# A change to a kernel

A Trainium2 kernel in raw Bass. Each change is traced through the code before it is run; then its result is given, and at the end why.

## The inputs

From the reference program:

~~~python
D_MODEL = 1024
BATCH = 1
SEQ = 128
DEPTH = 2
DEC_BATCH = 1
DEC_SEQ = 512
PAST_LEN = 128
GRID_W = 64
N_HEADS = 8
N_KV = 2
HEAD_DIM = 64
GQA = N_HEADS // N_KV
WINDOW = 128
BLOCK = 128
ATT_SCALE = HEAD_DIM ** -0.5
ROPE_BASE = 10000.0
ROPE_PAIRS = HEAD_DIM // 4
DN_HEADS = 4
DK = 128
DV = 128
DN_CONV = 5
CHUNK = 64
N_DIR = 2
ATT_Q = N_HEADS * HEAD_DIM
ATT_KV = N_KV * HEAD_DIM
DN_QK = DN_HEADS * DK
DN_V = DN_HEADS * DV
DN_CONV_CH = 2 * DN_QK + DN_V
MIX_WIDTH = ATT_Q + DN_V
IN_DIM = ATT_Q + 2 * ATT_KV + DN_CONV_CH + DN_V + 2 * N_DIR * DN_HEADS
SPLIT_POINTS = (ATT_Q, ATT_Q + ATT_KV, ATT_Q + 2 * ATT_KV, ATT_Q + 2 * ATT_KV + DN_CONV_CH,
                ATT_Q + 2 * ATT_KV + DN_CONV_CH + DN_V,
                ATT_Q + 2 * ATT_KV + DN_CONV_CH + DN_V + N_DIR * DN_HEADS)
N_EXPERTS = 16
N_GROUPS = 4
EXPERTS_PER_GROUP = N_EXPERTS // N_GROUPS
TOP_K = 2
D_FF = 512
EPS = 1e-6
kernel_name = "hybrid_swa_gdn_grouped_moe_diffusion_step"
~~~

The reference program's inputs, by name, type and shape:

~~~text
x_prompt: float32 [1, 128, 1024]
x_sample: float32 [1, 512, 1024]
cache_k: float32 [1, 2, 128, 2, 64]
cache_v: float32 [1, 2, 128, 2, 64]
state_dn: float32 [1, 2, 2, 4, 128, 128]
c: float32 [1, 1024]
c_ctx: float32 [1024]
w_ada: float32 [2, 1024, 6144]
b_ada: float32 [2, 6144]
norm_attn: float32 [2, 1024]
norm_ffn: float32 [2, 1024]
w_in: float32 [2, 1024, 2832]
conv_w: float32 [2, 5, 1536]
a_log: float32 [2, 2, 4]
dt_bias: float32 [2, 2, 4]
q_norm: float32 [2, 64]
k_norm: float32 [2, 64]
sink: float32 [2, 8]
o_norm: float32 [2, 128]
w_out: float32 [2, 1024, 1024]
router_w: float32 [1024, 16]
router_bias: float32 [16]
w_gate: float32 [2, 16, 1024, 512]
w_up: float32 [2, 16, 1024, 512]
w_down: float32 [2, 16, 512, 1024]
~~~

## The kernel

This version passes the check below. Parts that the changes do not touch are left out, as marked.

~~~python
from contextlib import ExitStack
import concourse.bass as bass
from concourse import mybir
import math
import numpy as np
ALU = mybir.AluOpType
ACT = mybir.ActivationFunctionType
AX = mybir.AxisListType
F32 = mybir.dt.float32
I32 = mybir.dt.int32
F32R = mybir.dt.float32r
P = 128
D = 1024
# ... lines 14 to 17 left out
T = NT * P
GRID_W = 64
NH, NKV, HD = 8, 2, 64
GQA = NH // NKV
NDIR, DH, DK = 2, 4, 128
# ... lines 23 to 25 left out
ATT_Q, ATT_KV = NH * HD, NKV * HD
DNV = DH * DK
# ... lines 28 to 31 left out
NE, NG, EPG = 16, 4, 4
# ... lines 33 to 38 left out
LEVELS = [16, 32]
# ... lines 40 to 45 left out
MAXC = 2 * T // P + NE - 1
ZERO = 256
# ... lines 48 to 96 left out
class Phase:
    def __init__(self, nc, ctx, name, l=0):
        self.nc, self.ctx, self.name, self.l, self.sems, self.soft = nc, ctx, name, l, [], []
    def sb(self, name, shape, dt=F32):
        return self.ctx.enter_context(self.nc.sbuf_tensor(f"{self.name}_{name}_{self.l}", shape, dt))
    def sem(self, name):
        s = self.ctx.enter_context(self.nc.semaphore(f"{self.name}_{name}_{self.l}"))
# ... lines 104 to 128 left out
class FirstRows:
    COLS, STRIP = 2048, 32
    def __init__(self, ph, G, A, bank):
        self.G, self.A, self.bank = G, A, bank
# ... lines 133 to 140 left out
    def load_small(self, eng):
        A = self.A
        eng.wait_ge(self.cleared, 2)
        for j in range(4):
            at = slice(self.STRIP * j, self.STRIP * j + 2)
            eng.dma_start(self.bias[at, :], A.b_ada[0:1, j * 512:(j + 1) * 512].to_broadcast([2, 512])).then_inc(self.small_in, 16)
            if j >= 2:
                eng.dma_start(self.gains[at, :], A.norm_attn[0:1, (j - 2) * 512:(j - 1) * 512].to_broadcast([2, 512])).then_inc(self.small_in, 16)
# ... lines 149 to 227 left out
                dve.tensor_copy(G.beforeb[:, :], G.c("before"))
# ... lines 229 to 231 left out
def load_first(eng, A, G, l, queries, rows):
# ... lines 233 to 235 left out
    if rows:
        for n, dst in enumerate(G.mod_view):
            eng.dma_start(dst, A.mod_rows[l][:, n * D:(n + 1) * D].partition_broadcast(P)).then_inc(G.mod_in, 16)
def x_stats(ph, G, l, act, junk, ready):
# ... lines 240 to 246 left out
    act.activation(G.rstd[:, l, :], G.rstd[:, l, :], ACT.Ln, bias=G.eps[:, :], scale=1.0 / D).then_inc(lns, 1)
# ... lines 248 to 251 left out
        self.ph, self.G, self.A, self.l, self.which, self.hi_of, self.lo_of = ph, G, A, l, which, hi_of, lo_of
# ... lines 253 to 264 left out
        G, c, b = self.G, int(t > 0), t % self.nrow
# ... lines 266 to 288 left out
class Joined:
    def __init__(self, ph, G, A, l, R, place):
        self.G, self.A, self.l, self.R, self.place = G, A, l, R, place
# ... lines 292 to 305 left out
        act.activation(a, a, ACT.Copy, scale=self.R.gates[:, 0, t:t + 1]).then_inc(self.first, 1)
    def act_stats(self, act, t):
# ... lines 308 to 311 left out
        act.activation(r, r, ACT.Ln, bias=self.G.eps[:, :], scale=1.0 / D).then_inc(self.lns, 1)
# ... lines 313 to 315 left out
        G, a, b = self.G, self.place(t, 0), self.place(t, 1)
# ... lines 317 to 325 left out
def projection_phase(nc, l, A, G, M, before):
    QKH = NH + NKV
    NQK = 2 * DH
    with ExitStack() as ctx:
# ... lines 330 to 347 left out
        spare = M.kv[:, NT * DNV:2 * NT * DNV]
        ada = Adaln(ph, G, A, l, 0, hi_of, lo_of, spare[:, 0:2 * D].rearrange("p (a n) -> p a n", a=2), flat(cvs)[:, 0:D])
# ... lines 350 to 353 left out
        late = ph.sb("late", [P, 4, D])
# ... lines 355 to 363 left out
        def y_place(t, n):
            i = 2 * t + n
            if i < 3:
                return flat(G.qkv)[:, i * D:(i + 1) * D]
            if i == 3:
                return flat(G.qkvT)[:, KV_END:KV_END + D]
            if i < 6:
                return flat(M.qT)[:, (i - 4) * D:(i - 3) * D]
# ... lines 372 to 379 left out
        names = ("cw_in small_in ctx_in cw_turned cw_ready pads chan chan_taken conv_step conv_done silu_done rowp row_taken "
                 "w_hi w_lo tap0 chain head_sq head_ss head_ln head_rs k_rows prepped kv_out turn_p turn_a turn_v norm_sq_done ss_p norm_ln_done "
                 "rn_done normed x_ready e1 l1 ea nbexp lnb g_ready gc_p gc_read exps kt_p vt_p k_taken v_taken").split()
        s_ = {n: ph.sem(n) for n in names}
# ... lines 384 to 387 left out
        def take_turn(op, eng, n, sem, **kw):
# ... lines 389 to 392 left out
            else:
                ins = op(M.kT[:, (n - NT) * P:(n - NT + 1) * P], bank[:, 0:P], **kw)
# ... lines 395 to 408 left out
        def raw_block(n, of=ring):
# ... lines 410 to 417 left out
        with nc.Block() as block:
            @block.sync
            def _(sp):
                src = A.w_in[l:l + 1].rearrange("a (k p) n -> p (a k) n", p=P)
                for g, slices in enumerate(groups):
# ... lines 423 to 435 left out
                    if g == 1:
                        sp.dma_start(cwr[:, :], A.conv_w[l:l + 1].rearrange("a i (c p) -> (a i c) p", p=P)).then_inc(s_["cw_in"], 16)
                        sp.dma_start(gain[:, 0:NH, :], A.q_norm[l:l + 1, :].unsqueeze(1).to_broadcast([P, NH, HD])).then_inc(s_["small_in"], 16)
                        sp.dma_start(gain[:, NH:, :], A.k_norm[l:l + 1, :].unsqueeze(1).to_broadcast([P, NKV, HD])).then_inc(s_["small_in"], 16)
                        sp.dma_start(dtb[:, :], A.dt_bias[l:l + 1].rearrange("a d h -> a (d h)").to_broadcast([P, NDIR * DH])).then_inc(s_["small_in"], 16)
                        sp.dma_start(alog[:, :], A.a_log[l:l + 1].rearrange("a d h -> a (d h)").to_broadcast([P, NDIR * DH])).then_inc(s_["small_in"], 16)
# ... lines 442 to 541 left out
            def _(act):
                def take_row(r):
                    g, t = r // NT, r % NT
                    act.wait_ge(s_["rowp"], r + 1)
                    dst = [G.qkv[:, t, 0:ATT_Q], G.qkv[:, t, ATT_Q:], G.z[:, t, :]][g]
                    src = G.ps[:, 4 + r % 4, 0:dst.shape[1]]
                    if g == 0:
                        dst = dst.rearrange("p (j g d) -> p g j d", g=NKV, j=GQA)
# ... lines 550 to 552 left out
                    act.activation(dst, src, ACT.Copy).then_inc(s_["row_taken"], 1)
# ... lines 554 to 600 left out
                    if r >= 2 * NT - 2:
                        high(CB0 + r - (2 * NT - 2))
                if l == 0:
# ... lines 604 to 611 stand in the diff
                    if t >= 2:
                        act.wait_ge(s_["head_ss"], t - 1)
                    act.activation(sqh[:, t % 2, :], G.qkv[:, t, 0:QKH * HD], ACT.Square).then_inc(s_["head_sq"], 1)
# ... lines 615 to 620 left out
                for ct in range(CT):
# ... lines 622 to 636 left out
                        silu(ct - 1)
                    for n in turns_after.get(ct, ()):
                        if n % 2 == 0:
                            take_turn(act.activation, act, n, "turn_a", func=ACT.Copy)
                silu(CT - 1)
                load_ln_exp(act)
                act.wait_ge(s_["silu_done"], CT)
                square(0)
                act.wait_ge(s_["x_ready"], 1)
                act.activation(lo[:, :, :], lo[:, :, :], ACT.Exp).then_inc(s_["e1"], 1)
                act.activation(alog[:, :], alog[:, :], ACT.Exp).then_inc(s_["ea"], 1)
                act.activation(nb[:, :, :], G.ab[:, :, NDIR * DH:], ACT.Exp, scale=-1.0).then_inc(s_["nbexp"], 1)
# ... lines 649 to 659 left out
                act.activation(M.ecum[:, :, :, :], M.cum[:, :, :, :], ACT.Exp).then_inc(s_["exps"], 1)
                act.activation(M.dec[:, :, :, :], M.dec[:, :, :, :], ACT.Exp).then_inc(s_["exps"], 1)
                act.activation(M.gtot[:, :, :, :], M.gtot[:, :, :, :], ACT.Exp).then_inc(s_["exps"], 1)
# ... lines 663 to 666 left out
            def _(dve):
# ... lines 668 to 789 left out
                dve.wait_ge(s_["exps"], 3)
# ... lines 791 to 795 left out
class Units:
    STRIP, N = 32, 128
    NU = 6 * D // 512
    def __init__(self, ph, G, A, l):
        self.G, self.A, self.l = G, A, l
# ... lines 801 to 818 left out
        A = self.A
# ... lines 820 to 830 left out
        sp.dma_start(self.right, src[:, NT:KD, :]).then_inc(self.loaded, 16)
    def store(self, sp, i):
        l, u = self.todo[i]
# ... lines 834 to 843 stand in the diff
    def all_stored(self, sp):
        for i in range(2):
# ... lines 846 to 861 left out
    def products(self, pe, n):
# ... lines 863 to 873 left out
        for j in range(4):
            mm = pe.matmul(self.bank(j), self.G.c("ident")[0:rows, at:at + 1].to_broadcast([rows, self.STRIP]),
# ... lines 876 to 889 left out
def mixer_phase(nc, l, A, G, M):
    LV = len(LEVELS)
    PAIRN = NT * GQA
    FRONT = NT
    PER = (PAIRN - FRONT) // NT
    assert PAIRN == FRONT + PER * NT
    with ExitStack() as ctx:
# ... lines 897 to 903 left out
        S, pr, pT = carve(2, NDIR, DH, P), carve(NKV, 512), carve(NKV, 512)
# ... lines 905 to 910 left out
        NTb = ph.sb("NTb", [P, LV, 2, DH, HB])
# ... lines 912 to 919 left out
        names = ("chain sub par_in s_in s_zero yf_zero s_out r_p g_p kq_p t1_p xx_p yy_p t1l_p yl_p ks_p xz_p qs_p qku_p ds_p "
                 "e_done b_done bl_done nt_done qk_done x_done t1_done y_done yf_done t1l_done yo_done "
                 "z_done u2_done w_done oz_done o2_done sg_done st_done o_done inv_done "
                 "bt_out bl_out qk_out bt_in bl_in qk_in xy_in "
                 "sc_p stats exp_done norm_done pt_p pt_taken pv_p out_done").split()
        s_ = {n: ph.sem(n) for n in names}
        base_in = [ph.sem(f"base_in{g}") for g in range(3)]
        base_out = [ph.sem(f"base_out{g}") for g in range(3)]
        units = Units(ph, G, A, l)
        M.out_weights = units.out_weights
# ... lines 930 to 933 left out
        def lev(s, v, d, n=LV):
            return 2 * (n * s + v) + d + 1
# ... lines 936 to 960 left out
        with nc.Block() as block:
            @block.sync
            def _(sp):
                def front_out(s):
                    sp.wait_ge(s_["b_done"], at(s, 1))
                    for b in range(2):
                        sp.dma_start(large(A.base_b, s, b), eight_of(BtF[s % 2], b)).then_inc(s_["bt_out"], 16)
                    sp.wait_ge(s_["bl_done"], at(s, 1))
                    sp.dma_start(A.corner[s], flat(BtLF[s % 2])).then_inc(s_["bl_out"], 16)
                def base_load(s):
                    sp.wait_ge(s_["bt_out"], 32 * (s + 1))
                    sp.dma_start(V[rows_of(s), 0], small(A.base_b, s, 0)).then_inc(base_in[group(s)], 16)
                    sp.dma_start(W[rows_of(s)], small(A.base_b, s, 1)).then_inc(base_in[group(s)], 16)
                    sp.wait_ge(s_["bl_out"], 16 * (s + 1))
                def qk_store(s):
                    sp.wait_ge(s_["qk_done"], at(s, 1))
                    sp.dma_start(A.qk_table[s], QKF.rearrange("p d h n -> p (d h n)")).then_inc(s_["qk_out"], 16)
                def bt_load(s):
                    if s:
                        sp.wait_ge(s_["nt_done"], lev(s - 1, LV - 1, 1))
                    for b in range(2):
                        sp.dma_start(eight_of(Bt, b), large(A.base_b, s, b)).then_inc(s_["bt_in"], 16)
                def bl_load(s):
                    if s:
                        sp.wait_ge(s_["t1l_p"], s)
                    sp.dma_start(flat(BtL), A.corner[s]).then_inc(s_["bl_in"], 16)
# ... lines 987 to 991 left out
                def scatter(s):
                    sp.wait_ge(s_["inv_done"], group(s) + 1)
# ... lines 994 to 1008 left out
                sp.dma_start(sinks[:, :], A.sink[l:l + 1, :].to_broadcast([P, NH])).then_inc(s_["par_in"], 16)
                sp.dma_start(vctx[:, :], A.cache_v[0, l:l + 1].rearrange("a s k d -> (a s) (k d)")).then_inc(s_["par_in"], 16)
                sp.dma_start(S[:, 1], A.state_dn[0, l:l + 1].rearrange("a d h k v -> k (a d) h v")).then_inc(s_["s_in"], 16)
                units.load(sp, 0)
                units.load_small(sp)
                sp.wait_ge(G.base_zero, 32)
                front_out(0)
# ... lines 1016 to 1021 stand in the diff
                        qk_load(0)
                    if s == 2:
                        scatter(0)
# ... lines 1025 to 1055 stand in the diff
                sub = Chain(pool, s_["sub"])
                def inverses(g):
                    p = ROWS[g]
# ... lines 1059 to 1063 left out
                    sub.link(pool.tensor_copy(R[p], G.c("unit")[p].rearrange("p (r c) -> p r c", c=SB).unsqueeze(1).to_broadcast([n, 2, SB, SB])))
                    sub.link(pool.tensor_tensor(R[p, :, 1:, 0], R[p, :, 1:, 0], V[p, :, 0, 1:], ALU.subtract))
                    for j in range(1, SB - 1):
                        rest, done = SB - 1 - j, j + 1
                        part = outer[p, :, 0:rest * done].rearrange("p d (a b) -> p d a b", b=done)
                        sub.link(pool.tensor_tensor(part, V[p, :, j, j + 1:].unsqueeze(3).to_broadcast([n, 2, rest, done]),
                                                    R[p, :, j, 0:done].unsqueeze(2).to_broadcast([n, 2, rest, done]), ALU.mult))
                        sub.link(pool.tensor_tensor(R[p, :, j + 1:, 0:done], R[p, :, j + 1:, 0:done], part, ALU.subtract))
                    pool.tensor_copy(Rt[p], R[p].rearrange("p d r c -> p d c r")).then_inc(s_["inv_done"], 1)
                    pool.wait_ge(s_["inv_done"], g + 1)
                def masked(s):
                    pool.wait_ge(s_["bt_in"], 32 * (s + 1))
                    for v in range(LV):
                        for d in range(2):
                            if s:
                                pool.wait_ge(s_["t1_p"], lev(s - 1, v, d))
                            pool.tensor_tensor(NTb[:, v, d], Bt[:, d], row(G.c(f"level{LEVELS[v]}_{d}"), DH),
                                               ALU.mult).then_inc(s_["nt_done"], 1)
                def kept(s):
                    tt, st = tiles(s), 0 if s == 0 else 1
                    for d in range(2):
                        if s == 0:
                            pool.wait_ge(s_["s_zero"], 1)
                        else:
                            pool.wait_ge(s_["st_done"], at(s - 1, d))
                        if s == 1:
                            pool.wait_ge(s_["s_in"], 16)
                        pool.tensor_tensor(Sg[:, d], S[:, st, d], col(M.gtot[:, d, tt[d], :]), ALU.mult).then_inc(s_["sg_done"], 1)
# ... lines 1092 to 1099 left out
                units.clear(pool)
                pool.memset(S[:, 0], 0.0).then_inc(s_["s_zero"], 1)
                pool.memset(YF[:, :, :, :], 0.0).then_inc(s_["yf_zero"], 1)
                pool.wait_ge(units.cleared, 1)
                pool.wait_ge(s_["s_zero"], 1)
# ... lines 1105 to 1118 left out
            def _(pe):
                def scores(n):
# ... lines 1121 to 1124 left out
                    for kv in range(NKV):
                        mm = pe.matmul(G.ps[:, 4 + kv, 0:k], q(kv), M.kT[half(kv), own[0] * P:own[0] * P + k],
                                       start=True, stop=(t == 0))
                    if t:
                        for kv in range(NKV):
                            mm = pe.matmul(G.ps[:, 4 + kv, k:k + P], q(kv), M.kT[half(kv), T:T + PAST], start=False,
# ... lines 1131 to 1138 left out
                def turn(n):
                    t, j, run = pair(n)
                    pe.wait_ge(s_["norm_done"], n + 1)
                    if n:
                        pe.wait_ge(s_["out_done"], n)
                    for kv in range(NKV):
                        for i in range(len(run)):
                            tr = pe.transpose(G.ps[:, 6 + kv, i * P:(i + 1) * P], pr[:, kv, i * P:(i + 1) * P], G.c("ident"))
                    tr.then_inc(s_["pt_p"], 1)
# ... lines 1148 to 1159 left out
                def next_scores(n):
                    if n:
                        values(n - 1)
                    scores(n)
                    units.products(pe, n)
                def four(b, lhsT, rhs, sem):
                    for h in range(DH):
                        mm = pe.matmul(G.ps[:, b, h * P:(h + 1) * P], lhsT(h), rhs(h), start=True, stop=True)
                    mm.then_inc(s_[sem], 1)
# ... lines 1169 to 1178 left out
                def gram(s):
                    for d, t in enumerate(tiles(s)):
                        if s:
                            pe.wait_ge(s_["qk_done"], at(s - 1, d))
                        four(2 + d, keys(t), keys(t), "g_p")
                def decays(s):
                    for d, t in enumerate(tiles(s)):
                        if s:
                            pe.wait_ge(s_["e_done"], at(s - 1, d))
                        for h in range(DH):
                            pe.matmul(G.ps[:, d, h * P:(h + 1) * P], M.g[:, d, t, h:h + 1].to_broadcast([P, P]),
# ... lines 1190 to 1193 left out
                for s in range(FRONT):
                    for d, t in enumerate(tiles(s)):
                        pe.wait_ge(s_["bl_done"], at(s, d))
                        four(2 + d, keys(t), queries(t), "kq_p")
                    if s + 1 < FRONT:
                        decays(s + 1)
                    if s:
                        turn(s - 1)
                    if s + 1 < FRONT:
                        gram(s + 1)
                    next_scores(s)
                for s in range(NT):
                    tt, st, m = tiles(s), 0 if s == 0 else 1, FRONT + PER * s
                    kT, qT = [keys(t) for t in tt], [queries(t) for t in tt]
                    for v in range(LV):
                        for d in range(2):
                            pe.wait_ge(s_["nt_done"], lev(s, v, d))
                            if v:
                                pe.wait_ge(s_["x_done"], lev(s, v - 1, d))
                            else:
                                pe.wait_ge(s_["xy_in"], 64 * (s + 1))
                                if s:
                                    pe.wait_ge(s_["o_done"], at(s - 1, d))
# ... lines 1217 to 1224 stand in the diff
                                pe.wait_ge(s_["y_done"], lev(s, v - 1, d, LV - 1))
                            elif s:
                                pe.wait_ge(s_["st_done"], at(s - 1, d))
                            else:
                                pe.wait_ge(s_["qk_done"], at(FRONT - 1, d))
# ... lines 1230 to 1236 stand in the diff
                    for h in range(DH):
                        for d in range(2):
# ... lines 1239 to 1250 stand in the diff
                        for d in range(2):
                            mm = pe.matmul(G.ps[half(d), 3, h * HB:(h + 1) * HB], T1L[half(1 - d), h, :],
                                           YF[half(1 - d), d, h, half(1 - d)], start=True, stop=True)
                    mm.then_inc(s_["yl_p"], 1)
                    turn(m)
                    four(2, qT[0], lambda h: S[:, st, 0, h, :], "qs_p")
                    pe.wait_ge(s_["yo_done"], s + 1)
                    four(3, qT[1], lambda h: S[:, st, 1, h, :], "qs_p")
                    next_scores(m + 1)
                    for d in range(2):
                        pe.wait_ge(s_["z_done"], at(s, d))
                        four(d, lambda h: YF[:, d, h, :], lambda h: z[:, d, h, :], "xz_p")
                    for d in range(2):
                        pe.wait_ge(s_["u2_done"], at(s, d))
                        pe.wait_ge(s_["oz_done"], at(s, d))
                        four(2 + d, lambda h: M.krow[:, tt[d], h * P:(h + 1) * P], lambda h: u2[:, d, h, :], "ds_p")
                    turn(m + 1)
                    pe.wait_ge(s_["qk_in"], 16 * (s + 1))
                    for d in range(2):
                        pe.wait_ge(s_["w_done"], at(s, d))
                        four(d, lambda h: QK[:, d, h, :], lambda h: w[:, d, h, :], "qku_p")
                    next_scores(m + 2)
                turn(PAIRN - 1)
                values(PAIRN - 1)
            @block.scalar
            def _(act):
                def exps(n):
                    nk = len(pair(n)[2]) * P
                    act.wait_ge(s_["stats"], n + 1)
                    act.activation(es[:, :], sx[:, :], ACT.Exp)
                    for kv in range(NKV):
                        ins = act.activation(pr[:, kv, 0:nk], G.ps[:, 4 + kv, 0:nk], ACT.Exp, bias=nm[:, kv:kv + 1],
                                             scale=ATT_SCALE, accum_out=rsum[:, kv:kv + 1])
                    ins.then_inc(s_["exp_done"], 1)
# ... lines 1285 to 1298 left out
                for s in range(FRONT):
                    if s:
                        exps(s - 1)
                    if s + 1 < FRONT:
# ... lines 1303 to 1309 stand in the diff
                        for d in range(2):
# ... lines 1311 to 1316 stand in the diff
                    act.activation(flat(T1L[:, :, :]), G.ps[:, 2, 0:256], ACT.Copy, scale=-1.0).then_inc(s_["t1l_done"], 1)
                    take(m)
                    for d in range(2):
# ... lines 1320 to 1323 left out
                        ins.then_inc(s_["oz_done"], 1)
                    exps(m + 1)
                    for d in range(2):
# ... lines 1327 to 1333 stand in the diff
                ch = Chain(dve, s_["chain"])
                def out(n):
                    t, j, run = pair(n)
                    dve.wait_ge(s_["pv_p"], n + 1)
                    if n == FRONT:
                        dve.wait_ge(s_["bl_out"], 16 * FRONT)
                    dve.tensor_copy(M.aT[:, j, t * P:(t + 1) * P], G.ps[:, 6, 0:P]).then_inc(s_["out_done"], 1)
                def stats(n):
                    t, j, run = pair(n)
                    nk = len(run) * P
                    if n:
                        out(n - 1)
                    else:
                        dve.wait_ge(s_["par_in"], 32)
                        ch.link(dve.tensor_scalar(nsinks[:, :], sinks[:, :], -1.0, None, ALU.mult))
                    dve.wait_ge(s_["sc_p"], n + 1)
                    ch.link(dve.tensor_reduce(mx[:, :], G.ps[:, 4:6, 0:nk], AX.X, ALU.max))
                    ch.link(dve.scalar_tensor_tensor(out=nm[:, :], in0=mx[:, :], scalar=-ATT_SCALE, in1=nsink[:, j, :],
                                                     op0=ALU.mult, op1=ALU.min))
                    dve.tensor_tensor(sx[:, :], nm[:, :], sink[:, j, :], ALU.add).then_inc(s_["stats"], 1)
                def norm(n):
                    nk = len(pair(n)[2]) * P
                    units.take(dve, n)
                    dve.wait_ge(s_["exp_done"], n + 1)
                    ch.link(dve.tensor_tensor(rden[:, :], rsum[:, :], es[:, :], ALU.add))
                    ch.link(dve.reciprocal(rden[:, :], rden[:, :]))
                    for kv in range(NKV):
                        ins = dve.tensor_scalar(pr[:, kv, 0:nk], pr[:, kv, 0:nk], rden[:, kv:kv + 1], None, ALU.mult)
                    ins.then_inc(s_["norm_done"], 1)
# ... lines 1363 to 1376 left out
                for s in range(FRONT):
                    if s:
                        stats(s - 1)
# ... lines 1380 to 1382 left out
                        dve.tensor_tensor(QKF[:, d], bank(2 + d), E[:, d], ALU.mult).then_inc(s_["qk_done"], 1)
                    if s:
# ... lines 1385 to 1395 stand in the diff
                            if v:
                                dve.wait_ge(s_["x_done"], lev(s, v - 1, d))
                            dve.tensor_tensor(X[:, d], X[:, d], blocks(d, 1), ALU.subtract).then_inc(s_["x_done"], 1)
                            dve.wait_ge(s_["yy_p"], lev(s, v, d))
                            if v < LV - 1:
                                dve.tensor_tensor(Y[:, d], Y[:, d], blocks(2 + d), ALU.subtract).then_inc(s_["y_done"], 1)
                            else:
                                dve.wait_ge(s_["y_done"], lev(s, v - 1, d, LV - 1))
                                if s == 0:
                                    dve.wait_ge(s_["yf_zero"], 1)
                                for b in range(2):
                                    ins = dve.tensor_tensor(YF[half(b), d, :, half(b)], Y[half(b), d], blocks(2 + d)[half(b)],
# ... lines 1408 to 1413 stand in the diff
                    for d in range(2):
                        ins = dve.tensor_copy(YF[half(d), d, :, half(1 - d)], blocks(3)[half(d)])
                    ins.then_inc(s_["yo_done"], 1)
                    for d in range(2):
                        dve.wait_ge(s_["ks_p"], at(s, d))
# ... lines 1419 to 1421 left out
                    stats(m + 1)
# ... lines 1423 to 1425 left out
                    norm(m + 1)
                    for d in range(2):
                        dve.wait_ge(s_["ds_p"], at(s, d))
                        dve.wait_ge(s_["sg_done"], at(s, d))
                        if s == 1:
                            dve.wait_ge(s_["s_in"], 16)
                        dve.tensor_tensor(S[:, st, d], Sg[:, d], bank(2 + d), ALU.add).then_inc(s_["st_done"], 1)
                    if s == 0:
                        dve.wait_ge(s_["bt_out"], 32 * FRONT)
                        dve.wait_ge(s_["qk_out"], 16 * FRONT)
                    for d in range(2):
                        dve.wait_ge(s_["qku_p"], at(s, d))
                        if first_visit(s, d):
                            dve.wait_ge(s_["oz_done"], at(s, d))
                        else:
# ... lines 1441 to 1448 stand in the diff
    with ExitStack() as ctx:
        ph = Phase(nc, ctx, "tail", l)
# ... lines 1451 to 1453 left out
        wo, gate, tmp, gain = (G.carve(a, s) for a, s in ((KA * D, (KD - KA, D)), (KD * D, (2, D)), ((KD + 2) * D, (2, 512)), ((KD + 3) * D, (DK,))))
        rows = M.kv[:, 0:3 * D].rearrange("p (b n) -> p b n", n=D)
        sqb = M.kv[:, 0:NT * DNV].rearrange("p (t n) -> p t n", n=DNV)
        mT, hT = G.qkvT[:, 0:DH, 0:T], (G.qkvT[:, DH:DH + 4, 0:T], G.carve(1024, (4, T)))
        assert 1024 + 4 * T <= KA * D
# ... lines 1459 to 1469 left out
        of_k = pool_of(M.kT[:, :])
        of_qkv = pool_of(G.qkv[:, :, :].rearrange("p t n -> p (t n)"))
        shift = of_q(2, D)
        scale = ph.sb("scale2", [P, 2, D])
# ... lines 1474 to 1490 left out
        ge = ph.sb("ge", [P, 2 * NT, MAXC + 1])
        onec = ph.sb("chunk_hot", [P, 2 * NT, MAXC], BF16)
        cidx, pp = ph.sb("chunk_of", [P, 2 * NT]), ph.sb("place_of", [P, 2 * NT])
        tokc = ph.sb("token_hot", [P, 2 * NT, 2, MAXC], BF16)
        names = ("wd_in gain_in gate_in mrow_in row2_in rt_in raw_in h_out0 h_out1 h_out2 chain sq_done ss_done ln_done rs_done z_done mix_ready turned "
                 "m_took out_p mul_done x_done xt_p x_took x_sq ms_done lnx rstd_done scaled h_ready mrow_p mcol_done rwc_done "
                 "brow_p brow_done logit_p lg_done sig_done sel_ready cnt_p pos_p nch_done base_p hot_done idx_p idx_ready").split()
        s_ = {n: ph.sem(n) for n in names}
        with nc.Block() as block:
            @block.sync
            def _(sp):
                w = A.w_out[l:l + 1].rearrange("a k n -> (a k) n")
                sp.dma_start(gain, A.o_norm[l:l + 1, :].to_broadcast([P, DK])).then_inc(s_["gain_in"], 16)
                for which in range(2):
                    src = A.mod_rows[l][:, (3 + which) * D:(4 + which) * D].rearrange("c (k p) -> c k p", p=P)
# ... lines 1506 to 1508 left out
                sp.dma_start(rb[:, :], A.router_bias.unsqueeze(0).to_broadcast([P, NE])).then_inc(s_["rt_in"], 16)
# ... lines 1510 to 1512 left out
                sp.dma_start(gate, A.mod_rows[l][:, 2 * D:3 * D].partition_broadcast(P)).then_inc(s_["gate_in"], 16)
                sp.dma_start(shift, A.mod_rows[l][:, 3 * D:4 * D].partition_broadcast(P)).then_inc(s_["row2_in"], 16)
                sp.dma_start(scale[:, :, :], A.mod_rows[l][:, 4 * D:5 * D].partition_broadcast(P)).then_inc(s_["row2_in"], 16)
                sp.wait_ge(s_["out_p"], NR)
                sp.wait_ge(s_["x_done"], NR)
# ... lines 1518 to 1533 left out
            def _(pe):
# ... lines 1535 to 1542 left out
                def turn(t):
                    pe.wait_ge(s_["mix_ready"], t + 1)
                    if t:
                        pe.wait_ge(s_["m_took"], t)
                    for k in range(DH):
                        tr = pe.transpose(G.ps[:, BM, k * P:(k + 1) * P], M.o[:, t, k * P:(k + 1) * P], G.c("ident"))
                    tr.then_inc(s_["turned"], 1)
                def x_turn(r):
                    t, h = r // 2, r % 2
                    pe.wait_ge(s_["x_done"], r + 1)
# ... lines 1553 to 1570 left out
                turn(0)
                pe.wait_ge(s_["mcol_done"], 1)
                pe.wait_ge(s_["rt_in"], 32)
                for c in range(2):
                    for k in range(KD):
                        mm = pe.matmul(G.ps[:, BL, c * NE:(c + 1) * NE], mcol[:, c * KD + k:c * KD + k + 1].to_broadcast([P, P]),
# ... lines 1577 to 1579 left out
                for r in range(NR):
# ... lines 1581 to 1586 left out
                    if r % 2 == 0 and r // 2 + 1 < NT:
                        turn(r // 2 + 1)
# ... lines 1589 to 1609 left out
                pe.matmul(G.ps[:, BX + 1, 32:32 + NE + 1], nch[:, 0:1].to_broadcast([NE, P]), G.c("before")[0:NE, 0:NE + 1],
                          start=True, stop=True).then_inc(s_["base_p"], 1)
                pe.wait_ge(s_["hot_done"], 1)
                for i in range(2 * NT):
                    mm = pe.matmul(G.ps[:, BO, 0:2 * MAXC], onep[:, i, :], tokc[:, i].rearrange("p a c -> p (a c)"),
# ... lines 1615 to 1617 left out
            def _(act):
# ... lines 1619 to 1638 left out
                for r in range(NR):
# ... lines 1640 to 1644 left out
                    act.wait_ge(s_["x_done"], r + 1)
                    if r:
                        act.wait_ge(s_["x_sq"], r)
                    act.activation(junk[:, :], G.x[:, t, h * 512:(h + 1) * 512], ACT.Square, scale=D ** -0.5,
# ... lines 1649 to 1667 left out
            def _(dve):
# ... lines 1669 to 1674 left out
                def add(r):
# ... lines 1676 to 1681 left out
                    dve.tensor_tensor(xs, xs, tmp[:, r % 2, :], ALU.add).then_inc(s_["x_done"], 1)
# ... lines 1683 to 1693 left out
                def ranks(out, c, v, n):
                    m = v.shape[1]
                    ch.link(dve.tensor_tensor(c, v.unsqueeze(2).to_broadcast([P, m, n, n]), v.unsqueeze(3).to_broadcast([P, m, n, n]),
                                              ALU.is_gt))
                    for k in range(1, n):
                        ins = dve.tensor_tensor(c[:, :, k, 0:k], v[:, :, 0:k], v[:, :, k:k + 1].to_broadcast([P, m, k]), ALU.is_ge)
# ... lines 1700 to 1801 left out
def expert_phase(nc, l, A, G, R):
    with ExitStack() as ctx:
# ... lines 1804 to 1831 left out
        def for_experts(eng, chunk):
            def expert(e, final):
                n = eng.value_load(R.chunks[0:1, bass.ds(e, 1)], min_val=1, max_val=NT)
                base = eng.value_load(R.base[0:1, bass.ds(e, 1)], min_val=0, max_val=MAXC - 1)
                with eng.If(n > 1):
                    with eng.Fori(0, NT - 1) as c:
                        with eng.If(n > c + 1):
                            chunk(e, nc.s_assert_within(base + c, 0, MAXC - 1), False, final)
                chunk(e, eng.value_load(R.last[0:1, bass.ds(e, 1)], min_val=0, max_val=MAXC - 1), True, final)
# ... lines 1841 to 1843 left out
        with nc.Block() as block:
            @block.sync
            def _(sp):
# ... lines 1847 to 1854 left out
                sp.dma_start(G.gate_view, A.mod_rows[l][:, 5 * D:6 * D].partition_broadcast(P)).then_inc(G.gate_in, 16)
            @block.gpsimd
            def _(pool):
# ... lines 1858 to 1866 left out
                total = pool.value_load(R.base[0:1, NE:NE + 1], min_val=1, max_val=MAXC)
# ... lines 1868 to 1870 left out
            def _(pe):
                def turn(k, first, until):
                    if first == 0:
                        pe.wait_ge(gathered, k * 16 + 16)
                    for n in range(first, until):
                        tr = pe.transpose(turned[:, n * P:(n + 1) * P], xg[:, n:D:KD], G.c("ident"))
                    if until == KD:
                        tr.then_inc(xt_p, 1)
# ... lines 1879 to 1891 left out
                turn(0, 0, KD)
                def chunk(e, k, last, final):
# ... lines 1894 to 1905 left out
                    turn(k + 1, 0, 4)
                    hid_turn(k, 0)
                    turn(k + 1, 4, 6)
                    hid_turn(k, 1)
                    turn(k + 1, 6, KD)
                    pe.wait_ge(ya, k + 1)
                    pe.wait_ge(yd, k + 1)
                    for q in range(KF):
# ... lines 1914 to 1918 left out
                        for h in range(2):
                            w = slice(q % 2 * D + h * 512, q % 2 * D + (h + 1) * 512)
# ... lines 1921 to 1924 left out
                        for h in range(2):
                            w = slice(q % 2 * D + h * 512, q % 2 * D + (h + 1) * 512)
# ... lines 1927 to 1933 left out
            def _(act):
# ... lines 1935 to 1947 left out
                def chunk(e, k, last, final):
# ... lines 1949 to 1977 left out
                    dst = A.y_table.rearrange("(c p) n -> c p n", p=P)[bass.ds(k, 1)].rearrange("a p n -> p (a n)")
                    act.dma_start(dst, y[:, :]).then_inc(y_out, 16)
                for_experts(act, chunk)
                total = act.value_load(R.base[0:1, NE:NE + 1], min_val=1, max_val=MAXC)
# ... lines 1982 to 2022 left out
def combine_phase(nc, l, A, G, R):
    with ExitStack() as ctx:
        ph = Phase(nc, ctx, "combine", l)
        yy = ph.sb("yy", [P, NT, 2, D])
# ... lines 2027 to 2029 left out
        with nc.Block() as block:
            @block.sync
            def _(sp):
                for t in range(NT):
                    dst = A.y_prompt[0] if t == 0 else A.y_sample[0][(t - 1) * P:t * P, :]
                    sp.wait_ge(added, t + 1)
                    sp.dma_start(dst, G.x[:, t, :]).then_inc(x_out, 16)
                sp.wait_ge(x_out, 16 * NT)
            @block.gpsimd
            def _(pool):
                for t in range(NT):
                    for n in range(2):
                        pool.indirect_dma_start(out=yy[:, t, n, :], out_offset=None, in_=A.y_table,
# ... lines 2043 to 2066 left out
def build(nc, A, const_cols, n_const, layers=DEPTH):
    with ExitStack() as top:
        def sb(name, shape, dt=F32, ctx=top):
            return ctx.enter_context(nc.sbuf_tensor(name, shape, dt))
        G = Names()
        G.ps = top.enter_context(nc.psum_tensor("ps", [P, 8, 512], F32))
        G.const = sb("consts_sb", [P, n_const])
        G.c = lambda name: G.const[:, const_cols[name][0]:const_cols[name][1]]
        G.x = sb("x_sb", [P, NT, D])
        G.eps, G.lnq = sb("eps", [P, 1]), sb("lnq", [P, 1])
        G.zero = sb("zero", [P, ZERO])
        G.eyeb, G.maskb = sb("eye_bf", [P, P], BF16), sb("mask_bf", [P, 2, P], BF16)
        G.onesb, G.beforeb = sb("ones_bf", [P, P], BF16), sb("before_bf", [P, P], BF16)
        def rounded(name, shape):
            with nc.sbuf_tensor(name, shape, F32R) as t:
                return t
        G.raw_r = rounded("shared_r", [P, PIECES * PIECE])
        G.raw = sb("shared", [P, PIECES * PIECE])
# ... lines 2085 to 2090 left out
        G.carve = carve
        G.first_view = carve(0, (KD, 512))
        G.mod_view = [carve(KD * 512 + n * 2 * D, (2, D)) for n in range(2)]
# ... lines 2094 to 2100 stand in the diff
                  ["gathered"] + [f"y_got{t}" for t in range(NT)]}
        A.mod_rows = [nc.dram_tensor(f"mod_rows{l}", [2, 6 * D], F32, kind="Internal").ap() for l in range(layers)]
        A.h_table = nc.dram_tensor("h_table", [T, D], F32, kind="Internal").ap()
        A.y_table = nc.dram_tensor("y_table", [MAXC * P, D], F32, kind="Internal").ap()
        A.base_b, A.base_x, A.base_y = (nc.dram_tensor(n, [BASE_PAD], F32, kind="Internal").ap() for n in ("base_b", "base_x", "base_y"))
        A.corner = nc.dram_tensor("corner", [NT, P, DH * HB], F32, kind="Internal").ap()
        A.qk_table = nc.dram_tensor("qk_table", [NT, P, NDIR * DH * P], F32, kind="Internal").ap()
# ... lines 2108 to 2111 left out
        for l, R in enumerate(choices):
            with ExitStack() as moe:
# ... lines 2114 to 2116 left out
                R.idx = sb(f"slot_tokens_{l}", [P, MAXC + 1], I32, ctx=moe)
                R.raw = G.carve(0, (PIECES, PIECE))
                with ExitStack() as mixer:
# ... lines 2120 to 2132 left out
                    M.kT = sb(f"kT_{l}", [P, T + PAST], ctx=mixer)
# ... lines 2134 to 2136 left out
                    R.xg = M.o[:, 0:D // DNV, :].rearrange("p t n -> p (t n)")
# ... lines 2138 to 2144 left out
_OUTS = [("y_prompt", (1, SEQ, D)), ("y_sample", (1, DEC_SEQ, D)), ("new_k", (1, DEPTH, SEQ, NKV, HD)),
# ... lines 2146 to 2160 left out
    A = Names()
    (A.x_prompt, A.x_sample, A.cache_k, A.cache_v, A.state_dn, A.c, A.c_ctx, A.w_ada, A.b_ada, A.norm_attn, A.norm_ffn,
     A.w_in, A.conv_w, A.a_log, A.dt_bias, A.q_norm, A.k_norm, A.sink, A.o_norm, A.w_out, A.router_w, A.router_bias,
     A.w_gate, A.w_up, A.w_down) = [args[name] for name in _INS]
    A.consts = args["consts"]
    A.y_prompt, A.y_sample, A.new_k, A.new_v, A.new_state = [args[name] for name, _ in _OUTS]
# ... lines 2167 to 2169 left out
~~~

## The check

Each version is built for the chip and then run in the instruction-level simulator with its race detector on. The run must end, and the outputs must be finite and agree with the reference within bounds. A version can fail by a data race, a semaphore race, a deadlock, NaN or inf, wrong values, a read of memory that it has not written, or a refusal by the build. The simulator fills memory that was never written with NaN and refuses most reads of bytes that still belong to an earlier tile.

## Change 1, to the kernel above

~~~diff
--- before.py
+++ after.py
@@ -604,8 +604,6 @@
                     for table in (A.base_x, A.base_y):
                         dst = table.rearrange("(p m n) -> p m n", p=P, n=ZERO)
                         act.dma_start(dst, G.zero[:, :].unsqueeze(1).to_broadcast([P, BASE_PAD // (P * ZERO), ZERO])).then_inc(G.base_zero, 16)
-                    dst = A.y_table.rearrange("(p c) n -> p (c n)", p=P).rearrange("p (m n) -> p m n", n=ZERO)
-                    act.dma_start(dst, G.zero[:, :].unsqueeze(1).to_broadcast([P, MAXC * D // ZERO, ZERO])).then_inc(G.y_zero, 16)
                 act.wait_ge(s_["row_taken"], 2 * NT)
                 act.wait_ge(ada.h_ready, NT)
                 for t in range(NT):
@@ -834,10 +832,11 @@
         for c in range(2):
             sp.dma_start(self.A.mod_rows[l][c:c + 1, u * 512:(u + 1) * 512].rearrange("a (j n) -> (a j) n", n=self.N),
                          self.rows[c:P:self.STRIP, i % 2, :]).then_inc(self.out[i % 2], 16)
-    def after_pair(self, sp, n):
+    def load_after(self, sp, n):
         if 1 <= n < len(self.todo):
             sp.wait_ge(self.done, n)
             self.load(sp, n)
+    def store_after(self, sp, n):
         if 2 <= n < len(self.todo) + 2:
             sp.wait_ge(self.ready, n - 1)
             self.store(sp, n - 2)
@@ -1016,6 +1015,11 @@
                 base_load(0)
                 for s in range(FRONT):
                     qk_store(s)
+                    if s + 1 < FRONT:
+                        front_out(s + 1)
+                    units.load_after(sp, s)
+                    if s + 1 < FRONT:
+                        base_load(s + 1)
                     if s == 1:
                         bt_load(0)
                         bl_load(0)
@@ -1025,31 +1029,30 @@
                     if s == 3:
                         x_load(0)
                         y_load(0)
-                    if s + 1 < FRONT:
-                        front_out(s + 1)
-                        base_load(s + 1)
-                    units.after_pair(sp, s)
+                    units.store_after(sp, s)
                 for s in range(NT):
                     m = FRONT + PER * s
+                    units.load_after(sp, m)
                     if s < 2:
                         scatter(2 * s + 1)
                         scatter(2 * s + 2)
-                    units.after_pair(sp, m)
+                    units.store_after(sp, m)
                     if s + 1 < NT:
                         bt_load(s + 1)
+                        bl_load(s + 1)
                         x_load(s + 1)
-                        bl_load(s + 1)
                         y_load(s + 1)
-                    units.after_pair(sp, m + 1)
+                    units.load_after(sp, m + 1)
+                    units.store_after(sp, m + 1)
                     if s == 1:
                         sp.wait_ge(s_["st_done"], at(0, 1))
                         sp.dma_start(A.new_state[0, l:l + 1].rearrange("a d h k v -> k (a d) h v"), S[:, 0]).then_inc(s_["s_out"], 16)
+                    units.load_after(sp, m + 2)
                     if s + 1 < NT:
                         qk_load(s + 1)
-                    units.after_pair(sp, m + 2)
+                    units.store_after(sp, m + 2)
                 units.all_stored(sp)
                 units.load_out_weights(sp)
-                sp.wait_ge(G.y_zero, 16)
                 sp.wait_ge(s_["s_out"], 16)
             @block.gpsimd
             def _(pool):
@@ -1217,8 +1220,8 @@
                                 else:
                                     pe.wait_ge(s_["e_done"], at(FRONT - 1, d))
                             eight(d, 0, lambda h: NTb[:, v, d, h, :], lambda h: X[:, d, h, :], "t1_p")
-                        if v == 0:
-                            turn(m - 1)
+                        if v == 1:
+                            next_scores(m)
                         for d in range(2):
                             pe.wait_ge(s_["t1_done"], lev(s, v, d))
                             if v:
@@ -1230,7 +1233,13 @@
                             eight(d, 1, lambda h: Y[:, d, h, :], lambda h: T1[:, d, h, :], "xx_p")
                             eight(2 + d, 0, lambda h: T1[:, d, h, :], lambda h: Y[:, d, h, :], "yy_p")
                         if v == 0:
-                            next_scores(m)
+                            turn(m - 1)
+                    if s == 0:
+                        pe.wait_ge(s_["s_zero"], 1)
+                    if s == 1:
+                        pe.wait_ge(s_["s_in"], 16)
+                    pe.wait_ge(s_["x_done"], lev(s, LV - 1, 0))
+                    four(0, kT[0], lambda h: S[:, st, 0, h, :], "ks_p")
                     pe.wait_ge(s_["x_done"], lev(s, LV - 1, 1))
                     pe.wait_ge(s_["yf_done"], at(s, 0))
                     pe.wait_ge(s_["bl_in"], 16 * (s + 1))
@@ -1239,12 +1248,7 @@
                             mm = pe.matmul(G.ps[half(1 - d), 2, h * HB:(h + 1) * HB], BtL[half(d), h, :],
                                            X[half(d), d, h, :], start=True, stop=True)
                     mm.then_inc(s_["t1l_p"], 1)
-                    if s == 0:
-                        pe.wait_ge(s_["s_zero"], 1)
-                    if s == 1:
-                        pe.wait_ge(s_["s_in"], 16)
-                    for d in range(2):
-                        four(d, kT[d], lambda h: S[:, st, d, h, :], "ks_p")
+                    four(1, kT[1], lambda h: S[:, st, 1, h, :], "ks_p")
                     pe.wait_ge(s_["t1l_done"], s + 1)
                     pe.wait_ge(s_["yf_done"], at(s, 1))
                     for h in range(DH):
@@ -1303,7 +1307,6 @@
                         decayed(s + 1)
                     if s:
                         take(s - 1)
-                exps(FRONT - 1)
                 for s in range(NT):
                     tt, m = tiles(s), FRONT + PER * s
                     for v in range(LV):
@@ -1311,6 +1314,7 @@
                             act.wait_ge(s_["t1_p"], lev(s, v, d))
                             act.activation(flat(T1[:, d]), G.ps[:, d, 0:256], ACT.Copy).then_inc(s_["t1_done"], 1)
                         if v == 0:
+                            exps(m - 1)
                             take(m - 1)
                     exps(m)
                     act.wait_ge(s_["t1l_p"], s + 1)
@@ -1327,7 +1331,7 @@
                         act.wait_ge(s_["u2_done"], at(s, d))
                         act.activation(flat(w[:, d]), G.ps[:, d, :], ACT.Copy).then_inc(s_["w_done"], 1)
                     take(m + 1)
-                    exps(m + 2)
+                exps(PAIRN - 1)
                 take(PAIRN - 1)
             @block.vector
             def _(dve):
@@ -1385,11 +1389,10 @@
                         norm(s - 1)
                     if s + 1 < FRONT:
                         blocked(s + 1)
-                stats(FRONT - 1)
-                norm(FRONT - 1)
                 for s in range(NT):
                     tt, st, m = tiles(s), 0 if s == 0 else 1, FRONT + PER * s
                     sc = lambda a, d: col(a[:, d, tt[d], :])
+                    stats(m - 1)
                     for v in range(LV):
                         for d in range(2):
                             dve.wait_ge(s_["xx_p"], lev(s, v, d))
@@ -1408,6 +1411,7 @@
                                                             ALU.subtract)
                                 ins.then_inc(s_["yf_done"], 1)
                         if v == 0:
+                            norm(m - 1)
                             stats(m)
                     norm(m)
                     dve.wait_ge(s_["yl_p"], s + 1)
@@ -1441,8 +1445,8 @@
                             dve.wait_ge(s_["o2_done"], second_visits(s, d))
                         dve.tensor_tensor(M.o[:, tt[d], :].rearrange("p (h n) -> p h n", h=DH), oz[:, d], bank(d),
                                           ALU.add).then_inc(s_["o_done"], 1)
-                    stats(m + 2)
-                    norm(m + 2)
+                stats(PAIRN - 1)
+                norm(PAIRN - 1)
                 out(PAIRN - 1)
         ph.close()
 def tail_phase(nc, l, A, G, M, R):
@@ -2094,7 +2098,7 @@
         G.gate_view = carve(4 * PIECE, (2, D))
         G.rstd = sb("rstd", [P, layers, NT])
         G.q_in, G.mod_in, G.gate_in = (top.enter_context(nc.semaphore(n)) for n in ("first_weights_in", "first_rows_in", "gate_rows_in"))
-        G.y_zero, G.base_zero = (top.enter_context(nc.semaphore(n)) for n in ("y_zero", "base_zero"))
+        G.base_zero = top.enter_context(nc.semaphore("base_zero"))
         G.condT = sb("condT", [P, KD, FirstRows.STRIP])
         G.const_cols = const_cols
         G.soft = {n: top.enter_context(nc.semaphore(n)) for n in
~~~

### Trace

1. The hunks in order.
   - Projection ACT: the zero fill of `A.y_table` and its `G.y_zero` increment go.
   - `Units`: `after_pair` is split into `load_after` and `store_after`.
   - Mixer SP front: `front_out(s + 1)`, a load and `base_load(s + 1)` move ahead of `bt_load(0)`, `scatter(0)` and `x_load(0)`.
   - Mixer SP main: unit loads move earlier, `bl_load` goes before `x_load`, and the `y_zero` wait goes.
   - PE: `turn(m - 1)` follows the v=0 products and `next_scores(m)` follows the v=1 t1 products. The `ks_p` product for d=0 (bank 0) moves up; the one for d=1 (bank 1) stays after T1L.
   - ACT: `exps(m - 1)` goes inside v=0; `exps(PAIRN - 1)` follows the loop.
   - DVE: `stats(m - 1)` heads the iteration, `norm(m - 1)` follows v=0, and the last pair follows the loop.
   - Build: semaphore `y_zero` is removed.

2. Who writes `y_table` before the combine gather? `chunk` stores `y` into block k for every k = base+c and for `R.last`, so each expert's counted chunks are written, at least one per expert. The gather is indirect, by chosen slots. A slot belongs to a counted chunk by the chunk accounting, although the index arithmetic is in left-out lines. The zero fill only covered rows past the total, or rows no slot names. All printed uses of `y_zero` are removed together. `base_zero` still gets its two increments of 16, and `sp.wait_ge(G.base_zero, 32)` matches.

3. Constants: GQA=4 and NT=5 (one prompt tile and four sample tiles), so PAIRN=20, FRONT=5, PER=3, m = 5, 8, 11, 14, 17. Pair m-1 is 4, 7, 10, 13, 16. After the loop 19 remains: DVE `stats(19)`, `norm(19)`, `out(19)`; ACT `exps(19)`, `take(19)`; PE `turn(19)`, `values(19)`, with `scores(19)` issued as m+2 at s=4. Every pair occurs once on each engine.

4. Can the s=0 order block? PE issues t1 for v=0, waits `t1_done`, issues xx and yy, then `turn(4)` waits `norm_done` 5. ACT copies T1 for both d first, then `exps(4)` waits `stats` 5. DVE gives that at the head: `stats(4)` needs `pv_p` 4 and `sc_p` 5, both from the front loop's last `next_scores(4)`. DVE then consumes xx and yy, and `norm(4)` finds `exp_done` 5. `turn(4)` also needs `out_done` 4, given by `out(3)` inside `stats(4)`. The chain runs.

5. Then ACT `take(4)` follows the transposes. DVE enters `stats(5)`, whose `out(4)` waits `pv_p` 5. PE reaches `values(4)` after the v=1 t1 products, which need `nt_done` 3 and 4 and `x_done` 1 and 2, already given. ACT has finished `take(4)`, so `values(4)` and `scores(5)` proceed. DVE finishes `stats(5)` and only then waits xx for v=1, which PE issues after `next_scores(5)`. ACT copies T1 for v=1 before `exps(5)`. No cycle closes. At s=1 the same holds with 7 and 8; at s=4 with 16 and 17.

6. Shared softmax buffers. Does `exps(m)` overwrite `pr` before `turn(m - 1)` has read it? ACT order is `exps(m-1)`, `take(m-1)`, `exps(m)`; `take` depends on the transposes, so the reads are past. Does it overwrite `rsum` or `es` before `norm(m - 1)`? It waits `stats` m+1, and DVE performs `norm(m - 1)` earlier with a completed `norm_done` chain behind the turn. `nm` and `sx` are rewritten by `stats(m)` only after `norm(m - 1)` waited `exp_done`. Across iterations the order is `norm(m+1)`, then `stats(m+2)`. These close.

7. Bank 0 for the early ks. Its readers are ACT's T1 copy, covered by PE's `t1_done` wait, and DVE's X subtraction, covered by the new `pe.wait_ge(s_["x_done"], lev(s, LV - 1, 0))`. That value is 2(2s+1)+1: 3 at s=0, 7 at s=1, 19 at s=4. The next value up, for d=1, is waited before `four(1, ...)`. So no PSUM collision arises; the Trainium skill's PSUM page makes any two-engine access to one bank and quadrant at once an error, and these waits order it. `ks_p` still rises d=0 then d=1, agreeing with DVE's `at(s, d)`.

8. Operand S for the early ks: s=0 waits `s_zero`, s=1 waits `s_in` 16, and later trips had `st_done` of the previous trip waited in v=0. The zero and load waits moved up with the product. T1L in bank 2 still follows `yf_done` at(s,0), and bank 3 follows at(s,1).

9. T1 in SBUF: ACT writes T1 for v=1 after `t1_p` of v=1. The tensor engine page states that matmuls start and complete in program order, so the v=0 xx and yy reads of T1 are complete. Bank 0's first half is rewritten by t1 v=1 only after `x_done` of v=0. Good.

10. SP front. At s=1: `qk_store(1)`, `front_out(2)` waits DVE's `blocked(2)`, which follows `norm(0)`. `load_after(1)` waits `done` 1, from products(1). `base_load(2)` waits `bt_out` 96, and exactly six stores of 16 have been issued by then, so no later increment can meet it early. At s=3, `front_out(4)` needs `norm(2)`, hence load 1 from trip s=1. `bt_load(0)` and `bl_load(0)` read blocks whose stores `base_load(0)` already awaited. `base_load(3)` now precedes `scatter(0)` but fills other rows and another group's `base_in`; `inverses(0)` needs only its own group. The full row map is left out.

11. SP main. s=0: `load_after(5)` waits products(5), in v=1 of this trip. `scatter(1)` and `scatter(2)` wait only the inverses. `bl_load(1)` waits `t1l_p` 1, which needs next_scores(5) and unit 4, already loaded. `load_after(6)` waits products(6). `load_after(7)` waits products(7), which follow the qku products, and now precedes `qk_load(1)`. s=1: `load_after(8)` waits products(8), in v=1 of trip 1.
    Do stores come too late? `take(n)` may need store n-2, issued in `store_after(n)`. `store_after(6)` follows `bl_load(1)`, whose PE work precedes `turn(5)` and needs no `norm(6)`. `store_after(7)` follows `qk_load(1)`, whose likely user wait is on pair 6 work, while `take(7)` comes in the next trip. Load and store touch different buffers (weights against `self.rows`).

12. The unit products' bank is left out, but products(n) still lie between values(n-1) and turn(n), and `units.take(dve, n)` still precedes `norm_done` n+1, so the relative order is kept.

13. Weighing: every rotated call keeps its per-engine sequence and no wait cycle appears. The riskiest new access is the ks product into bank 0, closed by the added `x_done` wait for d=0. The remaining doubt is the unfilled `y_table` and left-out waits in `x_load`, `y_load` and `qk_load`. The forecast is a pass.

Verdict before the run: it passes the check (chance of passing: 84 in 100).

### Result

The version failed with a data race.

~~~text
RaceCondition: Single-core race (core 0)
WRITE(shared) without proper synchronization with prior op READ(shared) which is Pool instruction #14, but this WRITE is only synchronized with Pool instructions through #8. The current op is SDMA packets on HWDGE queue of SP (qSPDynamicHW) engines 0,1,2,3,4,5,6,7,8,9,10,11,12,13,14,15 (#72 on engine 0).
Prior Instruction I-2383 :  PL TensorTensor wait:S[mixer_sub_0]>=2 out=[dt.float32@shared_set+11792:[[12288, 32], [256, 2], [16, 15]]] in=[dt.float32@shared_set+11792:[[12288, 32], [256, 2], [16, 15]], dt.float32@shared_set+11265:[[12288, 32], [256, 2], [1, 15]]] op=AluOpType.subtract  update:S[mixer_sub_0]++1
Current Instruction I-2178 :  SP DMACopy wait:S[mixer_bt_out_0]>=128 out=[dt.float32@shared_set+11264:[[12288, 32], [16, 16], [1, 16]]] in=[dt.float32@base_b_set+396288:[[2064, 32], [128, 16], [1, 16]]] queue=qSPDynamicHW mode=Copy oob_is_err=True cce_op=AluOpType.bypass single_packet=False ant_dge_precooked=True  update:S[mixer_base_in2_0]+=16
~~~

## Trying a fix

The SP DMA waiting `bt_out` >= 128 and raising `base_in2` is `base_load(3)`: 32·(3+1) = 128. It writes `V` at 11264 on 32 partitions. Pool #14, after `sub` 2, is the subtract in `inverses(0)`, reading `V[p, :, 0, 1:]` from 11265 on those partitions; SP is ordered only through Pool #8. So sets 0 and 3 share rows, against step 10's "fills other rows". Formerly `scatter(0)` at s=2 awaited `inv_done` 1 before `base_load(3)`; the hunk that raised `base_load(s + 1)` above it set off the race. A repair can put `scatter(0)` first again. A bare wait would cure this pair, but would leave the scatter's reads, likely of `Rt`, queued after the reload. `base_load(4)` follows a trip later; its rows are likely free.

~~~diff
--- before.py
+++ after.py
@@ -1019,4 +1019,6 @@
                         front_out(s + 1)
                     units.load_after(sp, s)
+                    if s == 2:
+                        scatter(0)
                     if s + 1 < FRONT:
                         base_load(s + 1)
@@ -1025,6 +1027,4 @@
                         bl_load(0)
                         qk_load(0)
-                    if s == 2:
-                        scatter(0)
                     if s == 3:
                         x_load(0)
~~~

`scatter(0)` waits `inv_done` 1, which follows every `V` and `W` read of `inverses(0)`, so `base_load(3)` is ordered. No new blocking is likely: the older order had the same wait even before `front_out(3)`. No count changes. The remaining risk is `x_load(0)` now following `base_load(4)`: if its left-out wait on the scatter protected `Rt` from `inverses(2)`, a second race could show. Ring order or a Pool wait likely covers that, so a pass is expected. Chance of passing: 80 in 100.

The patched version passed the check.

The run confirms that with `scatter(0)` ahead of `base_load(3)` the check passes, also without the `y_table` fill; the patched version was not run on a chip. The patch cures the fault and gives up one part of the change: `base_load(3)` again queues behind `scatter(0)`. A wait in `base_load` would be another place. What the try says of `Rt` and of the rows of `base_load(4)` is a guess at left-out lines.

## Why change 1 failed

A rewrite must be ordered after every earlier reader; for a reader on another engine that takes a wait, direct or through other waits. Before the change, the `inv_done` wait inside `scatter(0)` protected `V` as well. A chip can be harmed too: by the Trainium skill's DMA page the DMA engines wait on no semaphore themselves, so the issuer must wait. An early load could feed stage 3's values into group 0's inverse.

The trace in hindsight. Step 10 went wrong. It noticed the exact move, then closed it with "`base_load(3)` now precedes `scatter(0)` but fills other rows and another group's `base_in`". A different semaphore says nothing about different memory, and the distinct rows were assumed, as its next sentence, on the left-out row map, half admits.

The printed code gave a warning. The inputs give five tiles. A stage has 128/16 = 8 small blocks for each of four heads, taking 16 from `LEVELS = [16, 32]`, so 32 partitions. Five stages need 160, but `V`'s leading axis is partitions, at most 128. Some stage must reuse rows. The count alone would still let four stages have rows of their own; which stage reuses which rows is shown by the message, since `rows_of` is left out. The question to ask was which wait kept `inverses(0)` ahead of that load once `scatter(0)` moved behind it.

Step 13's "no wait cycle appears" is no answer to a write after a read, and it ranked the bank 0 product as the riskiest access instead. Step 2 also misstates the removed fill: it did not cover only unused rows, since its destination was the whole of `A.y_table`. The patched version passed without that fill, so step 13's doubt about it did not come true in the check. The bank 0 waits in step 7 hold on the printed lines.

To carry over. When a load is hoisted above a call that contains a wait, list every buffer which that wait was protecting as well as its own. Multiply stages by partitions per stage against 128 to see whether some load must reuse rows, then find from the row map which one does and which engine may still read them.
